# A change to a kernel

A Trainium2 kernel in raw Bass. Each change is traced through the code before it is run; then its result is given, and at the end why.

## The inputs

From the reference program:

~~~python
D_MODEL = 1024
BATCH = 1
SEQ = 256
DEPTH = 2
CHUNK = 64
SB_BLOCK = 128
EPS = 1e-6
GLA_HEADS = 4
GLA_HEAD_K = 64
GLA_HEAD_V = 128
GLA_DK = GLA_HEADS * GLA_HEAD_K
GLA_DV = GLA_HEADS * GLA_HEAD_V
GLA_GATE_RANK = 16
GLA_GATE_NORMALIZER = 16.0
SB_HEADS = 8
SB_HEAD_DIM = 64
SB_D = SB_HEADS * SB_HEAD_DIM
MIX_WIDTH = GLA_DV + SB_D
IN_WIDTH = 2 * GLA_DK + 2 * GLA_DV + GLA_GATE_RANK + 3 * SB_D
CONV_WIDTH = 31
D_FF = -(-8 * D_MODEL // (3 * 256)) * 256
N_EVEN = (DEPTH + 1) // 2
N_ODD = DEPTH // 2
DEPTH_2 = 1
RET_HEADS = 4
RET_QK_DIM = 256
RET_V_DIM = 256
RET_QK = RET_HEADS * RET_QK_DIM
RET_V = RET_HEADS * RET_V_DIM
POOL_WINDOWS = (2, 4, 8, 16)
POOL_GROUPS = 4
POOL_GROUP_DIM = 256
POOL_WIDTH = POOL_GROUPS * POOL_GROUP_DIM
N_BRANCH = 2
IN_WIDTH_2 = 2 * RET_QK + 2 * RET_V + POOL_WIDTH + N_BRANCH * D_MODEL
D_FF_2 = 2816
ROPE_BASE = 10000.0
NORM_EPS = 1e-6
FFN_RES_WEIGHT = 0.5
_drawn_inputs = setup_inputs
def setup_inputs(seed=0):
    out = dict(first_inputs(seed))
    for name, value in second_inputs(seed + 1).items():
        if name != "x":
            out[name + "_2"] = value
    return out
def setup_inputs(seed=0):
    import zlib
    import numpy as np
    out = dict(_drawn_inputs(seed))
    spreads = {}
    factors = {'hy_sb_q_norm': 4.607,
     'hy_sb_k_norm': 5.044,
     'cv_b_pw1': 5.343,
     'cv_ln_b': 5.667,
     'cv_b_pw2': 3.514,
     'norm_ffn1_2': 8.0,
     'norm_mix_2': 5.706,
     'gate_bias_2': 8.0,
     'pool_scale_2': 25.351,
     'norm_ffn2_2': 29.088,
     'norm_final_2': 8.269}
    for name, (base, spread) in spreads.items():
        noise = np.random.default_rng([zlib.crc32(name.encode()), seed]).standard_normal(out[name].shape)
        drawn = base * np.exp(spread * noise) if base else spread * noise
        out[name] = __import__('jax').numpy.asarray(drawn.astype(out[name].dtype))
    for name, factor in factors.items():
        out[name] = (out[name] * factor).astype(out[name].dtype)
    return out
~~~

## The kernel

This version passes the check below. Parts that the changes do not touch are left out, as marked.

~~~python
from contextlib import ExitStack
import concourse.bass as bass
from concourse import mybir
P = 128
D = 1024
T = 256
FC = 11
FAST = 8
UC = 2048
R = 4
S = 4
PIECES = {0: 4, 1: 2, 2: 2}
# ... lines 13 to 25 left out
class Signals:
# ... lines 27 to 36 left out
    def up(self, name, *key, by=1):
        n = self.made[name] = self.made.get(name, 0) + by
        if key:
            assert self.counting or self.value[name, key] == n
            self.value[name, key] = n
        return self.sem(name), by
    def at(self, name, *key):
        name, key = self.same.get((name, key), (name, key))
        if self.counting:
            return self.sem(name), self.value.get((name, key), 1)
        return self.sem(name), self.value[name, key]
    def last(self, name):
        return self.sem(name), self.made[name]
    def alias(self, name, key, other, other_key):
        self.same[name, key] = other, other_key
class Banks:
    def __init__(self, signals):
        self.s, self.of, self.before = signals, {}, {}
# ... lines 55 to 58 left out
        self.of[key], self.before[key] = b, self.uses[b]
# ... lines 60 to 78 left out
        self.engine, self.met = engine, {}
    def wait_ge(self, sem, value):
        if self.met.get(sem.name, 0) < value:
            self.met[sem.name] = value
            self.engine.wait_ge(sem, value)
# ... lines 84 to 88 left out
def build(nc, xin, wst, wg, wg2, cst, par, brow, cosin, rmask, pmat, dft, w_dw, b_dw, out):
    NU = wst.shape[0]
    assert NU == sum(UNITS.values())
    with ExitStack() as ctx:
        def sb(name, shape, dt=F32):
            return ctx.enter_context(nc.sbuf_tensor(name, shape, dt))
        sig = Signals(nc, ctx)
        banks = Banks(sig)
        raw = sb("raw", [P, R, UC])
        whi = sb("whi", [P, S, UC], F32R)
        wlo = sb("wlo", [P, S, UC], F32R)
# ... lines 100 to 134 left out
            if len(shape) > 1:
                v = v.rearrange(f"p ({' '.join(names)}) -> p {' '.join(names)}",
                                **{c: s for c, s in zip(names, shape)})
            return v
        def tcols(t):
            return slice(P * t, P * t + P)
        def halves(b):
            return ps[b][:, :].rearrange("p (k c) -> p k c", k=2)
        ident = const("ident")
        U, n = {}, 0
        for name, count in UNITS.items():
            U[name] = n
            n += count
        def lo_at(v):
            return sig.at("lo", v)
        def hi(e, q, v):
            if v < NU:
                q.wait_ge(*sig.at("raw%d" % (v % R), v))
                if v >= S:
                    q.wait_ge(*sig.at("used", v - S))
                e.copy(whi[:, v % S, :], raw[:, v % R, :]).then_inc(*sig.up("hi", v))
        def lo(e, q, v):
            if v < NU:
                q.wait_ge(*sig.at("hi", v))
                if v >= S:
                    q.wait_ge(*sig.at("used", v - S))
# ... lines 161 to 166 stand in the diff
            q.wait_ge(*sig.at(f"raw{v}_{k}", v, k))
            s, cols = piece(v, n, k)
            e.copy(whi[:, s, cols], raw[:, s, cols]).then_inc(*sig.up("hi_piece", v, k))
        def lo_piece(e, q, v, n, k):
            s, cols = piece(v, n, k)
            q.wait_ge(*sig.at("hi_piece", v, k))
            e.tensor_tensor(wlo[:, s, cols], raw[:, s, cols], whi[:, s, cols].bitcast(F32),
                            ALU.subtract).then_inc(*sig.up("lo_piece", v, k))
            if k == n - 1:
                sig.alias("lo", (v,), "lo_piece", (v, k))
        def lo_quarter(e, q, v, k, ready="hi"):
            q.wait_ge(*sig.at(ready, v))
            if v >= S:
                q.wait_ge(*sig.at("used", v - S))
            cols = slice(UC // 4 * k, UC // 4 * k + UC // 4)
            e.scalar_tensor_tensor(out=wlo[:, v % S, cols], in0=raw[:, v % R, cols], scalar=1.0,
                                   in1=whi[:, v % S, cols].bitcast(F32), op0=ALU.mult,
                                   op1=ALU.subtract).then_inc(*sig.up("lo", v) if k == 3 else sig.up("lo_quarter", v, k))
        def hi_half(e, q, v, k):
            q.wait_ge(*sig.at("raw%d" % (v % R), v))
            if v in fast_units:
                q.wait_ge(*sig.at("mixed", v, 1))
            if v >= S:
                q.wait_ge(*sig.at("used", v - S))
            cols = slice(UC // 2 * k, UC // 2 * k + UC // 2)
            e.copy(whi[:, v % S, cols], raw[:, v % R, cols]).then_inc(*sig.up("hi", v) if k else sig.up("hi_half", v))
        def mm3(e, o, ah, al, bh, bl, start, stop, skip=False):
            e.matmul(o, ah, bh, start=start, stop=False, skip_group_check=skip)
            e.matmul(o, ah, bl, start=False, stop=False, skip_group_check=skip)
            return e.matmul(o, al, bh, start=False, stop=stop, skip_group_check=skip)
        def mm(e, o, a, b, start=True, stop=True, skip=False):
            return e.matmul(o, a, b, start=start, stop=stop, skip_group_check=skip)
        def tr(e, o, i):
            return e.transpose(o, i, ident[0:i.shape[0], 0:i.shape[0]])
        def h_at(stage, t, half):
            if stage is None:
                return sig.at(f"x{t}{half}", 0)
            if stage == "bp2":
                return sig.at("h_bias", t, half)
            return banks.emptied("acc", stage, t, half)
        def turn_x(e, q, name, after, t, half, src=None, to="x", ready=None):
            b = banks.take_turn(to, name, t, half)
            q.wait_ge(*banks.room(to, name, t, half))
            q.wait_ge(*(ready or h_at(after, t, half)))
            src = h[:, t, :] if src is None else src
            for i in range(4):
                k = 4 * half + i
                last = tr(e, ps[b][:, 128 * i:128 * i + 128], src[:, 128 * k:128 * k + 128])
            last.then_inc(*banks.full(to, name, t, half))
        def quarter(e, q, key, u, t, j, b, lh, ll, ready):
            if j == 0:
# ... lines 218 to 223 stand in the diff
                s = (u + j) % S
                last = mm3(e, ps[b][:, :], lh[:, kk, tcols(t)], ll[:, kk, tcols(t)], whi[:, s, 512 * k:512 * k + 512],
                           wlo[:, s, 512 * k:512 * k + 512], kk == 0, kk == 7)
            if j == 1:
                last.then_inc(*banks.full(key, t))
                if t == 1:
                    sig.alias("used", (u + 1,), f"full{b}", (key, t))
            elif t == 1:
                last.then_inc(*sig.up("used", u))
        def x_of(name):
            return lambda t, j: banks.emptied("x", name, t, j)
        def chunk(e, q, key, u, ready, bank=(4, 5), lh=xh, ll=xl):
            for t in range(2):
                for j in range(2):
                    quarter(e, q, key, u, t, j, bank[t], lh, ll, ready)
        def out_part(e, q, stage, u, t, k0, lh, ll, acc, first=False, last=False, high=None, low=None):
            q.wait_ge(*(sig.at("hi", u) if low else lo_at(u)))
            if first:
                for half in range(2):
                    banks.take(acc[half], "acc", stage, t, half)
                    q.wait_ge(*banks.room("acc", stage, t, half))
            parts = [(k, half, slice(1024 * k + 512 * half, 1024 * k + 512 * half + 512)) for k in range(2)
                     for half in range(2)]
            if low:
                q.wait_ge(*high)
                for k, half, c in parts:
                    mm(e, ps[acc[half]][:, :], lh[:, k0 + k, tcols(t)], whi[:, u % S, c], first and k == 0, False)
                q.wait_ge(*low)
                for k, half, c in parts:
                    mm(e, ps[acc[half]][:, :], ll[:, k0 + k, tcols(t)], whi[:, u % S, c], False, False)
                q.wait_ge(*lo_at(u))
                for k, half, c in parts:
                    end = mm(e, ps[acc[half]][:, :], lh[:, k0 + k, tcols(t)], wlo[:, u % S, c], False, False)
            else:
                for k, half, c in (sorted(parts, key=lambda x: x[1]) if last and stage == "n2" and t == 1 else parts):
                    end = mm3(e, ps[acc[half]][:, :], lh[:, k0 + k, tcols(t)], ll[:, k0 + k, tcols(t)],
                              whi[:, u % S, c], wlo[:, u % S, c], first and k == 0, last and k == 1)
                    if (last and stage == "n2") and t == 1 and k == 1 and half == 0:
                        end.then_inc(*banks.full("acc", stage, t, 0))
            if last:
                end.then_inc(*banks.full("acc", stage, t, 1))
                if t == 1:
                    sig.alias("used", (u,), f"full{acc[1]}", ("acc", stage, t, 1))
            elif t == 1:
                end.then_inc(*sig.up("used", u))
# ... lines 269 to 271 left out
        def norm_act(e, q, name, after, t, x_free=None):
# ... lines 273 to 275 left out
        def norm_half_act(e, q, name, t, half, x_free=None):
# ... lines 277 to 280 left out
            for i in range(4):
                k = 4 * half + i
                last = e.activation(xh[:, k, tcols(t)], ps[b][:, 128 * i:128 * i + 128], ACT.Copy, bias=0.0,
                                    scale=parm(name, k))
            last.then_inc(*sig.up("xh", name, t, half))
        def norm_square(e, q, name, after, t):
# ... lines 287 to 290 left out
            e.activation(junk, h[:, t, :], ACT.Square, bias=0.0, scale=1.0,
# ... lines 292 to 301 left out
        def norm_var(e, q, name, t):
            q.wait_ge(*sig.at("sumsq", name, t))
            e.tensor_scalar(rstd[:, t:t + 1], ss[:, t:t + 1], 1.0 / D, EPS, ALU.mult,
                            ALU.add).then_inc(*sig.up("var", name, t))
# ... lines 306 to 314 left out
        def residual(e, q, stage, before, t, acc, combined=None):
            q.wait_ge(*banks.filled("acc", stage, t, 1))
            for half in range(2):
                cols = slice(512 * half, 512 * half + 512)
                q.wait_ge(*(sig.at("combined", combined, t, half) if combined else h_at(before, t, half)))
                e.tensor_tensor(h[:, t, cols], ps[acc[half]][:, :], h[:, t, cols], ALU.add).then_inc(*banks.empty("acc", stage, t, half))
        def split_turned_act(e, q, to, name, t, half, dh, gain=None, y_free=None):
# ... lines 322 to 325 left out
            if gain is None:
                a = e.activation(dh[:, 4 * half:4 * half + 4, tcols(t)],
                                 ps[b][:, :].rearrange("p (k c) -> p k c", k=4), ACT.Copy, bias=0.0, scale=1.0)
            else:
                for i in range(4):
                    a = e.activation(dh[:, 4 * half + i, tcols(t)], ps[b][:, 128 * i:128 * i + 128], ACT.Copy, bias=0.0,
# ... lines 332 to 358 left out
        fast_units = [ff_down(U[x[0]], j) for x in FF.values() for j in range(FAST)]
# ... lines 360 to 369 left out
        def tensor_fast(e, q, f, u, j, products):
            s = u % S
            b11, t1, b21, b22 = (slice(512 * k, 512 * k + 512) for k in range(4))
            for p in products:
# ... lines 374 to 384 left out
                else:
                    wh, wl = whi[:, s, at], wlo[:, s, at]
# ... lines 387 to 389 left out
                elif p == 6:
                    last.then_inc(*sig.up("used", u))
            if j == FAST - 1 and 6 in products:
                sig.alias("used", (u,), "full6", ("fast", f, 6))
        def tensor_ffn(e, q, f):
            units, weight, before, following, _ = FF[f]
            u0 = U[units]
# ... lines 397 to 422 left out
            sig.alias("x_free", (f,), "full5", (f"{f}_in{FC - 1}", 1))
# ... lines 424 to 437 left out
            sig.alias("y_free", (f,), "full3", ("acc", f, 1, 1))
        def scalar_gate_ffn(e, q, f, j, t):
# ... lines 440 to 444 left out
            e.activation(sil[:, t, :], ps[banks.of[key, t]][:, 0:256], ACT.Silu, bias=0.0,
                         scale=rstd[:, t:t + 1]).then_inc(*sig.up("sil", f, j, t))
        def scalar_hidden(e, q, f, j):
            q.wait_ge(*banks.filled("hid", f, j))
            q.wait_ge(*sig.at("used", ff_down(U[FF[f][0]], FAST - 2 if j < FAST + 2 else FAST - 1)))
            k0 = 2 * (j % 4)
            e.activation(yh[:, k0:k0 + 2, :], halves(banks.of["hid", f, j]), ACT.Copy, bias=0.0,
                         scale=1.0).then_inc(*sig.up("yh", f, j))
        def scalar_turned(e, q, f, j):
# ... lines 454 to 460 left out
            e.activation(turned, ps[banks.of["hid", f, j]][:, :].rearrange("p (k c) -> p k c", k=4), ACT.Copy, bias=0.0,
                         scale=1.0).then_inc(*banks.empty("hid", f, j))
            q.wait_ge(*banks.emptied("hid", f, j))
            if j >= 2:
                q.wait_ge(*sig.at("used", ff_down(U[FF[f][0]], j - 2)))
# ... lines 466 to 471 left out
        def scalar_mixed(e, q, f, j):
            v = ff_down(U[FF[f][0]], j)
            q.wait_ge(*sig.at("mixed", v, 3))
            q.wait_ge(*(sig.at("used", ff_down(U[FF[f][0]], j - 1)) if j else sig.at("y_free", FF[f][4])))
            e.copy(mixh, mix).then_inc(*sig.up("mixed_hi", v))
        def scalar_ffn(e, q, f):
            units, weight, before, following, _ = FF[f]
            u0 = U[units]
# ... lines 480 to 505 left out
            e.activation(fastw[0], ps[FAST_BANK[0]][:, :], ACT.Copy, bias=0.0, scale=1.0).then_inc(*banks.empty("fast", f, 0))
# ... lines 507 to 530 left out
        def vector_gate_ffn(e, q, f, j, t):
# ... lines 532 to 538 left out
                    e.tensor_scalar(scale, rstd[:, t:t + 1], weight, None, ALU.mult).then_inc(*sig.up("scale", f, t))
# ... lines 540 to 546 left out
            sig.alias("hid", (f, j, t), f"empty{b}", (key, t))
        def vector_hidden(e, q, f, j):
            k0 = 2 * (j % 4)
            q.wait_ge(*sig.at("yh", f, j))
            e.tensor_tensor(yl[:, k0:k0 + 2, :], halves(banks.of["hid", f, j]), yh[:, k0:k0 + 2, :].bitcast(F32),
                            ALU.subtract).then_inc(*banks.empty("hid", f, j))
            sig.alias("yl", (f, j), f"empty{banks.of['hid', f, j]}", ("hid", f, j))
# ... lines 554 to 561 left out
        def vector_mix(e, q, f, j):
            v = ff_down(U[FF[f][0]], j)
            b11, b12, b21, b22 = (raw[:, v % R, 512 * k:512 * k + 512] for k in range(4))
            t3 = mix[:, 1, :]
            q.wait_ge(*sig.at("raw%d" % (v % R), v))
# ... lines 567 to 574 left out
        def vector_mix_rest(e, q, f, j):
            v = ff_down(U[FF[f][0]], j)
            b12, b21, b22 = (raw[:, v % R, 512 * k:512 * k + 512] for k in range(1, 4))
# ... lines 578 to 582 left out
        def vector_mixed(e, q, f, j):
            v = ff_down(U[FF[f][0]], j)
            q.wait_ge(*sig.at("mixed_hi", v))
            e.tensor_tensor(mixl, mix, mixh.bitcast(F32), ALU.subtract).then_inc(*sig.up("mixed_lo", v))
        def vector_combine(e, q, f, steps):
# ... lines 588 to 596 left out
            for step in steps:
                if step == 0:
                    q.wait_ge(*banks.filled("fast", f, 1))
                    o = part(0, 0)
                    e.tensor_tensor(o, product(1), o, ALU.add).then_inc(*banks.empty("fast", f, 1))
                if step == 1:
# ... lines 603 to 605 left out
                    e.tensor_tensor(o, o, c0, ALU.add).then_inc(*sig.up("combined", f, 0, 0))
                    q.wait_ge(*sig.at("combined", f, 0, 0))
                    q.wait_ge(*banks.filled("fast", f, 5))
                    e.tensor_tensor(c0, product(5), c0, ALU.add).then_inc(*banks.empty("fast", f, 5))
                    q.wait_ge(*banks.emptied("fast", f, 5))
                    q.wait_ge(*banks.filled("fast", f, 6))
                    e.tensor_tensor(c1, product(6), c0, ALU.add).then_inc(*banks.empty("fast", f, 6))
                if step == 2:
                    q.wait_ge(*banks.emptied("fast", f, 6))
                    q.wait_ge(*banks.filled("fast", f, 4))
                    e.tensor_tensor(c0, product(4), c0, ALU.add).then_inc(*sig.up("v"))
                    o = part(1, 0)
                    e.tensor_tensor(o, o, c1, ALU.add).then_inc(*sig.up("v"))
                    o = part(1, 1)
                    e.tensor_tensor(o, o, c1, ALU.add).then_inc(*sig.up("v"))
                    q.wait_ge(*sig.last("v"))
                    o = part(0, 1)
                    e.tensor_tensor(o, o, c0, ALU.add).then_inc(*sig.up("v"))
# ... lines 624 to 626 left out
                    sig.alias("combined", (f, 1, 0), f"empty{FAST_BANK[3]}", ("fast", f, 3))
                    o = part(1, 1)
                    e.tensor_tensor(o, product(4), o, ALU.add).then_inc(*banks.empty("fast", f, 4))
                    sig.alias("combined", (f, 1, 1), f"empty{FAST_BANK[4]}", ("fast", f, 4))
# ... lines 631 to 633 left out
                    e.tensor_tensor(o, product(2), o, ALU.add).then_inc(*banks.empty("fast", f, 2))
                    sig.alias("combined", (f, 0, 1), f"empty{FAST_BANK[2]}", ("fast", f, 2))
        def vector_ffn(e, q, f):
            units, weight, before, following, _ = FF[f]
            u0 = U[units]
# ... lines 639 to 703 left out
        def gpsimd_ffn(e, q, f):
# ... lines 705 to 707 left out
            for j in range(FAST):
# ... lines 709 to 712 left out
                e.tensor_tensor(s1, a21, a22, ALU.add).then_inc(*sig.up("sum1", f, j))
# ... lines 714 to 751 left out
        def scalar_heads(e, q, name, t):
# ... lines 753 to 756 left out
            e.activation(sqn[:, t, :], ps[banks.of[name, t]][:, :], ACT.Copy, bias=0.0,
                         scale=rstd[:, t:t + 1]).then_inc(*banks.empty(name, t))
        def vector_heads(e, q, name, t):
# ... lines 760 to 764 left out
            e.tensor_reduce(s8, tp.rearrange("p (h d) -> p h d", h=8), AXX, ALU.add).then_inc(*sig.up("v"))
            q.wait_ge(*sig.last("v"))
            e.tensor_scalar(s8, s8, 1.0 / 64, EPS, ALU.mult, ALU.add).then_inc(*sig.up("heads_var", name, t))
# ... lines 768 to 776 left out
        def scalar_heads_turned(e, q, name, t):
# ... lines 778 to 780 left out
            e.activation(HEADS[name][0][:, :, tcols(t)],
                         ps[banks.of["turned", name, t]][:, :].rearrange("p (k c) -> p k c", k=4), ACT.Copy, bias=0.0,
                         scale=gq8 if name == "sq" else parm("gk")).then_inc(*banks.empty("turned", name, t))
        def scalar_plain(e, q, name, t):
            q.wait_ge(*banks.filled(name, t))
            e.activation(PLAIN[name][:, t, :], ps[4 + t][:, :], ACT.Copy, bias=0.0,
# ... lines 787 to 802 left out
        def scalar_gate_rank(e, q):
            q.wait_ge(*banks.filled("glT"))
            q.wait_ge(*sig.last("sumsq"))
            e.activation(glT, ps[banks.of["glT",]][:, 0:256], ACT.Copy, bias=0.0, scale=1.0).then_inc(*banks.empty("glT"))
# ... lines 807 to 814 left out
        def vector_gate_log(e, q):
# ... lines 816 to 818 left out
            for t in range(2):
                q.wait_ge(*sig.at("rstd", "mix0", t))
                d = e.scalar_tensor_tensor(out=la[:, t, :], in0=ps[b][:, 256 * t:256 * t + 256], scalar=rstd[:, t:t + 1],
                                           in1=bg, op0=ALU.mult, op1=ALU.add)
            d.then_inc(*banks.empty("gate_log"))
        def scalar_gate_log(e, q):
# ... lines 825 to 827 left out
            e.activation(e1, la2, ACT.Abs, bias=0.0, scale=1.0).then_inc(*sig.up("a"))
            q.wait_ge(*sig.last("a"))
            e.activation(e1, e1, ACT.Exp, bias=0.0, scale=-1.0).then_inc(*sig.up("a"))
            q.wait_ge(*sig.last("a"))
            e.activation(e1, e1, ACT.Ln, bias=1.0, scale=1.0).then_inc(*sig.up("gate_ln", 0))
# ... lines 833 to 850 left out
        def scalar_decays(e, q):
            q.wait_ge(*banks.filled("rest"))
            q.wait_ge(*sig.at("log_a", 0))
            e.activation(e1, ps[banks.of["rest",]][:, :], ACT.Exp, bias=0.0, scale=1.0 / 16).then_inc(*banks.empty("rest"))
            q.wait_ge(*banks.filled("decay"))
            e.activation(st[:, 24:32], ps[banks.of["decay",]][:, 0:8], ACT.Exp, bias=0.0,
# ... lines 857 to 873 left out
        def scalar_z_scores(e, q, i):
# ... lines 875 to 880 left out
            e.activation(w, ps[i % 2][:, 0:384], ACT.Abs, bias=0.0, scale=1.0).then_inc(*sig.up("a"))
            q.wait_ge(*sig.last("a"))
            e.activation(w, w, ACT.Exp, bias=0.0, scale=-1.0).then_inc(*sig.up("a"))
            q.wait_ge(*sig.last("a"))
            e.activation(w, w, ACT.Ln, bias=1.0, scale=1.0).then_inc(*sig.up("z_ln", i))
# ... lines 886 to 919 left out
        def vector_z_between(e, q, i):
            ls, kp, w = zbufs[i % 2]
            q.wait_ge(*banks.filled("between", i))
            e.tensor_tensor(w, ls, ps[i % 2][:, 0:384], ALU.add).then_inc(*banks.empty("between", i))
        def scalar_z_between(e, q, i):
            w = zbufs[i % 2][2]
            q.wait_ge(*banks.emptied("between", i))
            e.activation(w, w, ACT.Exp, bias=0.0, scale=1.0).then_inc(*sig.up("z_exp", i))
# ... lines 928 to 947 left out
        def scalar_z_values(e, q, g):
            q.wait_ge(*banks.filled("sb", g))
            e.activation(yh[:, 4 + 2 * g:6 + 2 * g, :], halves(2 + g), ACT.Copy, bias=0.0,
# ... lines 951 to 966 left out
        def scalar_turn_q(e, q):
            q.wait_ge(*banks.filled("gqT"))
            e.activation(gqT, ps[banks.of["gqT",]][:, :].rearrange("p (j c) -> p j c", j=2), ACT.Copy, bias=0.0,
# ... lines 970 to 989 left out
        def vector_state(e, q, n):
# ... lines 991 to 1000 left out
            for g in range(2):
                rr, cc = slice(64 * g, 64 * g + 64), slice(P * g, P * g + P)
                for j in range(2):
# ... lines 1004 to 1006 left out
                    else:
                        d = e.scalar_tensor_tensor(out=cur[rr, j, cc], in0=prev[rr, j, cc],
                                                   scalar=st[rr, 24 + 4 * j + n:25 + 4 * j + n], in1=uu, op0=ALU.mult,
                                                   op1=ALU.add)
# ... lines 1011 to 1022 left out
        def scalar_queried(e, q, t):
            q.wait_ge(*banks.filled("queried", t))
            e.activation(mixn[:, t, 0:512], ps[banks.of["queried", t]][:, :], ACT.Copy, bias=0.0,
                         scale=1.0).then_inc(*banks.empty("queried", t))
        def vector_gla_square(e, q, t):
# ... lines 1028 to 1034 left out
            e.tensor_reduce(s4, tp.rearrange("p (h d) -> p h d", h=4), AXX, ALU.add).then_inc(*sig.up("v"))
            q.wait_ge(*sig.last("v"))
            e.tensor_scalar(s4, s4, 1.0 / 128, EPS, ALU.mult, ALU.add).then_inc(*sig.up("gla_var", t))
# ... lines 1038 to 1059 left out
        def tensor_low(e, q, t, j, ks):
            for k in ks:
                q.wait_ge(*sig.at("lo_piece", j, first_piece(j, k)))
                last = mm(e, ps[2 + t][:, :], xh[:, 4 * j + k, tcols(t)], wlo[:, j, 512 * k:512 * k + 512], False, j == 1 and k == 3)
            return last
        def tensor_hybrid(e, q):
# ... lines 1066 to 1093 left out
            tensor_low(e, q, 1, 0, (2, 3)).then_inc(*sig.up("used", 0))
# ... lines 1095 to 1101 left out
            sig.alias("used", (1,), "full3", ("sq", 1))
            u = U["sk"]
# ... lines 1104 to 1109 left out
            u = U["sv"]
# ... lines 1111 to 1119 left out
            u = U["gqk"]
# ... lines 1121 to 1132 left out
            u = U["gv"]
# ... lines 1134 to 1145 left out
            u = U["gr"]
# ... lines 1147 to 1155 left out
            sig.alias("x_free", ("mix0",), "full5", ("gr", 1))
            tensor_queried(e, q, 1)
            u = U["hout"]
# ... lines 1159 to 1174 left out
            sig.alias("y_free", ("mix0",), "full0", ("acc", "hy", 1, 1))
        def scalar_hybrid(e, q):
# ... lines 1177 to 1253 left out
            for t in range(2):
                q.wait_ge(*banks.emptied("gr", t))
                e.activation(srn[:, t, :], srn[:, t, :], ACT.Silu, bias=0.0, scale=1.0).then_inc(*sig.up("gr_silu", t))
# ... lines 1257 to 1440 left out
        def vector_glu_sum(e, q, j, t):
# ... lines 1442 to 1446 left out
            if (j, t) == (3, 1):
                e.scalar_tensor_tensor(out=glu[:, t, 256:512], in0=ps[4 + t][:, 256:512], scalar=rstd[:, t:t + 1],
                                       in1=bp1[:, 512 * j + 256:512 * j + 512], op0=ALU.mult,
                                       op1=ALU.add).then_inc(*sig.up("last_gate", 0))
                e.scalar_tensor_tensor(out=glu[:, t, 0:256], in0=ps[4 + t][:, 0:256], scalar=rstd[:, t:t + 1],
                                       in1=bp1[:, 512 * j:512 * j + 256], op0=ALU.mult,
                                       op1=ALU.add).then_inc(*banks.empty("pw1", j, t))
            else:
                e.scalar_tensor_tensor(out=glu[:, t, :], in0=ps[4 + t][:, :], scalar=rstd[:, t:t + 1],
                                       in1=bp1[:, 512 * j:512 * j + 512], op0=ALU.mult,
                                       op1=ALU.add).then_inc(*banks.empty("pw1", j, t))
# ... lines 1458 to 1466 left out
        def scalar_glu(e, q, j, t):
            q.wait_ge(*(sig.at("last_gate", 0) if (j, t) == (3, 1) else banks.emptied("pw1", j, t)))
            e.activation(glu[:, t, 256:512], glu[:, t, 256:512], ACT.Sigmoid, bias=0.0,
# ... lines 1470 to 1545 left out
        def vector_imag(e, q, c):
# ... lines 1547 to 1552 left out
            e.tensor_tensor(im, im, other, ALU.add).then_inc(*sig.up("imag", c))
# ... lines 1554 to 1605 left out
        def vector_moments(e, q, t):
# ... lines 1607 to 1610 left out
            e.tensor_scalar(mv[:, 2 * t + 1:2 * t + 2], mv[:, 2 * t + 1:2 * t + 2], EPS, None,
                            ALU.add).then_inc(*sig.up("ln_var", t))
# ... lines 1613 to 1621 left out
        def scalar_normed(e, q, t, c):
# ... lines 1623 to 1627 left out
            e.activation(xn[:, t, at:at + n], ps[conv_bank(t, c)][:, 0:n], ACT.Identity, bias=st[:, 88 + t:89 + t],
# ... lines 1629 to 1639 left out
        def scalar_silu(e, q, t, c):
# ... lines 1641 to 1644 left out
            if (t, c) == (0, 1):
                for g in range(2):
                    q.wait_ge(*banks.filled("freq", 2, g))
                for k in (0, 1):
                    d = e.activation(yh[:, k, tcols(0)], ps[b][:, P * k:P * k + P], ACT.Silu, scale=parm("ln_g", k),
                                     bias=parm("ln_b", k))
                d.then_inc(*sig.up("act_hi", 0, 1))
                for k in (0, 1):
                    d = e.activation(act[:, k, tcols(0)], ps[b][:, P * k:P * k + P], ACT.Silu, scale=parm("ln_g", k),
                                     bias=parm("ln_b", k))
                d.then_inc(*sig.up("first_act", 0))
                return
            for k in (c - 1, c):
                d = e.activation(act[:, k, tcols(t)], ps[b][:, P * (k % 4):P * (k % 4) + P], ACT.Silu,
                                 scale=parm("ln_g", k), bias=parm("ln_b", k))
# ... lines 1660 to 1674 left out
        def tensor_conv(e, q):
            x = x_of("mix1")
            for j in range(4):
                u = U["pw1"] + 2 * j
                for t in range(2):
                    banks.take(4 + t, "pw1", j, t)
                    for i in range(2):
# ... lines 1682 to 1685 left out
                        s = (u + i) % S
                        for k in range(4):
                            kk = 4 * i + k
                            last = mm3(e, ps[4 + t][:, :], xh[:, kk, tcols(t)], xl[:, kk, tcols(t)],
                                       whi[:, s, 512 * k:512 * k + 512], wlo[:, s, 512 * k:512 * k + 512], kk == 0, kk == 7)
                        if i == 1:
                            last.then_inc(*banks.full("pw1", j, t))
                        elif t == 1:
                            last.then_inc(*sig.up("used", u))
# ... lines 1695 to 1699 left out
                sig.alias("used", (u + 1,), "full5", ("pw1", j, 1))
            sig.alias("x_free", ("mix1",), "full5", ("pw1", 3, 1))
# ... lines 1702 to 1714 left out
            u = U["pw2"]
# ... lines 1716 to 1733 left out
            sig.alias("y_free", ("mix1",), "full3", ("acc", "cv", 1, 1))
        def scalar_conv(e, q):
            u = U["pw1"]
# ... lines 1737 to 1760 left out
            u = U["pw2"]
# ... lines 1762 to 1765 left out
        def vector_conv(e, q):
            u = U["pw1"]
# ... lines 1768 to 1831 left out
            u = U["pw2"]
# ... lines 1833 to 1838 left out
        def gpsimd_conv(e, q):
            norm_pool(e, q, "mix1", 1)
            q.wait_ge(*sig.at("ld_bp2", 0))
            for t in range(2):
                for half in range(2):
# ... lines 1844 to 1847 left out
                    e.tensor_tensor(h[:, t, cols], h[:, t, cols], bp2[:, cols], ALU.add).then_inc(*sig.up("h_bias", t, half))
# ... lines 1849 to 1865 left out
        R0 = U["p"]
        RACC = ((2, 3), (0, 1))
        RU = {"p0": R0, "p1": R0 + 2, "g10": R0 + 4, "g11": R0 + 6, "pw": R0 + 8, "v0": R0 + 9, "pu0": R0 + 11,
              "pu1": R0 + 13, "v1": R0 + 15, "q0": R0 + 17, "k0": R0 + 19, "q1": R0 + 21, "k1": R0 + 23, "gr0": R0 + 25,
# ... lines 1870 to 1882 left out
        def scalar_pooled(e, q, g):
            q.wait_ge(*banks.filled("pooled", g))
            q.wait_ge(*sig.at("y_free", "n1"))
            e.activation(yh[:, 2 * g:2 * g + 2, :], halves(banks.of["pooled", g]), ACT.Copy, bias=0.0,
# ... lines 1887 to 1891 left out
        def scalar_copied(e, q, key, j, t):
            q.wait_ge(*banks.filled(key, t))
            q.wait_ge(*sig.at("rstd", "nm", t))
            if key in ("v0", "v1"):
                q.wait_ge(*banks.filled("pooled", 3))
            e.activation(vn[:, t, 512 * j:512 * j + 512], ps[banks.of[key, t]][:, :], ACT.Copy, bias=0.0,
                         scale=rstd[:, t:t + 1]).then_inc(*banks.empty(key, t))
        def vector_gate(e, q, which, j, t):
# ... lines 1900 to 1906 left out
            e.scalar_tensor_tensor(out=dst[:, t, 512 * j:512 * j + 512], in0=ps[4 + t][:, :], scalar=rstd[:, t:t + 1],
                                   in1=gb[:, 1024 * which + 512 * j:1024 * which + 512 * j + 512], op0=ALU.mult,
                                   op1=ALU.add).then_inc(*banks.empty(key, t))
        def scalar_gate(e, q, which, j, t):
            g = (merged if which else sig0)[:, t, 512 * j:512 * j + 512]
            q.wait_ge(*banks.emptied(f"g{which}{j}", t))
            e.activation(g, g, ACT.Sigmoid, bias=0.0, scale=1.0).then_inc(*sig.up("gate_sig", which, j, t))
# ... lines 1914 to 1918 left out
        def vector_merge(e, q, j, t):
# ... lines 1920 to 1925 left out
            e.tensor_tensor(m, m, s, ALU.add).then_inc(*sig.up("merged", j, t))
        def scalar_pool_out(e, q):
            for g in range(4):
                q.wait_ge(*banks.filled("pw", g))
                for k in (2 * g, 2 * g + 1):
                    a = e.activation(yh[:, k, :], ps[g][:, 256 * (k % 2):256 * (k % 2) + 256], ACT.Copy, bias=0.0,
# ... lines 1932 to 1941 left out
        def vector_rotary(e, q, key, before, t):
# ... lines 1943 to 1947 left out
            def turned(out_, x_, by):
                return e.scalar_tensor_tensor(out=out_, in0=x_, scalar=r, in1=by, op0=ALU.mult, op1=ALU.mult)
# ... lines 1950 to 1964 left out
            e.tensor_tensor(o[:, :, 1, :], o[:, :, 1, :], w, ALU.add).then_inc(*sig.up("rotated", key, t))
# ... lines 1966 to 1972 left out
        def scalar_rotary_turn(e, q, key, t):
# ... lines 1974 to 1976 left out
            e.activation((qT if key[0] == "q" else kT)[:, :, tcols(t)],
                         ps[banks.of["rot", key, t]][:, :].rearrange("p (k c) -> p k c", k=4), ACT.Copy, bias=0.0,
# ... lines 1979 to 2012 left out
        def scalar_ret_norm(e, q, j):
            for t in range(2):
                q.wait_ge(*banks.filled("pv", 1, j))
                e.activation(vn[:, t, 512 * j:512 * j + 512], ps[2 + t][:, :], ACT.Copy, bias=0.0,
# ... lines 2017 to 2019 left out
        def vector_ret_norm(e, q, j):
            for t in range(2):
# ... lines 2022 to 2028 left out
                e.tensor_reduce(s2, r.rearrange("p (h d) -> p h d", h=2), AXX, ALU.add).then_inc(*sig.up("v"))
                q.wait_ge(*sig.last("v"))
                e.tensor_scalar(s2, s2, 1.0 / 256, EPS, ALU.mult, ALU.add).then_inc(*sig.up("ret_var", j, t))
# ... lines 2032 to 2037 left out
        def scalar_ret_gate(e, q, j, t):
# ... lines 2039 to 2041 left out
            q.wait_ge(*sig.at("rotated", "k1", 1))
            e.activation(gt, ps[4 + t][:, :], ACT.Silu, bias=0.0, scale=rstd[:, t:t + 1]).then_inc(*banks.empty(f"gr{j}", t))
# ... lines 2044 to 2048 left out
        def tensor_ret(e, q):
# ... lines 2050 to 2072 left out
            for g in range(4):
# ... lines 2074 to 2076 left out
                for dd in range(2):
                    for cc in range(2):
                        c = 512 * g + 256 * cc + P * dd
                        last = mm3(e, ps[g][:, 256 * dd:256 * dd + 256], whi[:, u % S, c:c + P], wlo[:, u % S, c:c + P],
                                   yh[:, 2 * g + cc, :], yl[:, 2 * g + cc, :], cc == 0, cc == 1)
                last.then_inc(*banks.full("pw", g))
            sig.alias("used", (u,), "full3", ("pw", 3))
# ... lines 2084 to 2086 left out
            sig.alias("y_free", ("pool",), "full1", ("pu1", 1))
            chunk(e, q, "v1", RU["v1"], x)
            chunk(e, q, "q0", RU["q0"], x)
            tensor_rotary_turn(e, q, "q0", 0)
            quarter(e, q, "k0", RU["k0"], 0, 0, 4, xh, xl, x)
            quarter(e, q, "k0", RU["k0"], 0, 1, 4, xh, xl, x)
            tensor_rotary_turn(e, q, "q0", 1)
            quarter(e, q, "k0", RU["k0"], 1, 0, 5, xh, xl, x)
            quarter(e, q, "k0", RU["k0"], 1, 1, 5, xh, xl, x)
            tensor_rotary_turn(e, q, "k0", 0)
            quarter(e, q, "q1", RU["q1"], 0, 0, 4, xh, xl, x)
            quarter(e, q, "q1", RU["q1"], 0, 1, 4, xh, xl, x)
            tensor_rotary_turn(e, q, "k0", 1)
            quarter(e, q, "q1", RU["q1"], 1, 0, 5, xh, xl, x)
            tensor_ret_scores(e, q, 0)
            tensor_ret_scores(e, q, 1)
            quarter(e, q, "q1", RU["q1"], 1, 1, 5, xh, xl, x)
            tensor_ret_values(e, q, 0)
            tensor_ret_values(e, q, 1)
            tensor_rotary_turn(e, q, "q1", 0)
            quarter(e, q, "k1", RU["k1"], 0, 0, 4, xh, xl, x)
            quarter(e, q, "k1", RU["k1"], 0, 1, 4, xh, xl, x)
            tensor_rotary_turn(e, q, "q1", 1)
            quarter(e, q, "k1", RU["k1"], 1, 0, 5, xh, xl, x)
            quarter(e, q, "k1", RU["k1"], 1, 1, 5, xh, xl, x)
            tensor_rotary_turn(e, q, "k1", 0)
            quarter(e, q, "gr0", RU["gr0"], 0, 0, 4, xh, xl, x)
            quarter(e, q, "gr0", RU["gr0"], 0, 1, 4, xh, xl, x)
            tensor_rotary_turn(e, q, "k1", 1)
# ... lines 2116 to 2129 left out
            sig.alias("x_free", ("nm",), "full5", ("g01", 1))
# ... lines 2131 to 2137 left out
            sig.alias("y_free", ("ret",), "full1", ("ru1", 1))
# ... lines 2139 to 2153 left out
            out_part(e, q, "ret", u + 3, 1, 6, xh, xl, RACC[1], last=True)
        def scalar_ret(e, q):
            norm_act(e, q, "nm", "n1", 1)
            hi(e, q, R0 + 3)
            for j in range(2):
                for t in range(2):
                    scalar_copied(e, q, f"p{j}", j, t)
                    hi(e, q, RU[f"p{j}"] + 4 + t)
            scalar_pooled(e, q, 0)
            scalar_gate(e, q, 1, 0, 0)
            scalar_pooled(e, q, 1)
            hi(e, q, RU["g10"] + 4)
            scalar_pooled(e, q, 2)
            scalar_gate(e, q, 1, 0, 1)
            scalar_pooled(e, q, 3)
            hi(e, q, RU["g10"] + 5)
            for t in range(2):
                scalar_gate(e, q, 1, 1, t)
                hi(e, q, RU["g11"] + 4 + t)
            scalar_pool_out(e, q)
            hi(e, q, RU["pw"] + 4)
            for t in range(2):
                scalar_copied(e, q, "v0", 0, t)
                hi(e, q, RU["v0"] + 4 + t)
            for j in range(2):
                for t in range(2):
# ... lines 2180 to 2200 stand in the diff
            scalar_rotary_turn(e, q, "k1", 1)
            hi(e, q, RU["gr0"] + 4)
            scalar_ret_gate(e, q, 0, 1)
            scalar_ret_norm(e, q, 1)
            hi(e, q, RU["gr0"] + 5)
            scalar_ret_gate(e, q, 1, 0)
            split_turned_act(e, q, "y", "ret", 0, 0, yh, None, sig.at("y_free", "pool"))
            hi(e, q, RU["gr1"] + 4)
            split_turned_act(e, q, "y", "ret", 1, 0, yh)
            scalar_ret_gate(e, q, 1, 1)
            hi(e, q, RU["gr1"] + 5)
            scalar_gate(e, q, 0, 0, 0)
            split_turned_act(e, q, "y", "ret", 0, 1, yh)
            hi(e, q, RU["g00"] + 4)
            split_turned_act(e, q, "y", "ret", 1, 1, yh)
            scalar_gate(e, q, 0, 0, 1)
            hi(e, q, RU["g00"] + 5)
            for t in range(2):
                scalar_gate(e, q, 0, 1, t)
                hi(e, q, RU["g01"] + 4 + t)
            hi(e, q, RU["ru0"] + 4)
            hi(e, q, RU["ru0"] + 5)
            split_turned_act(e, q, "x", "merge", 0, 0, xh, None, sig.at("x_free", "nm"))
            hi(e, q, RU["ru1"] + 4)
            split_turned_act(e, q, "x", "merge", 1, 0, xh)
            hi(e, q, RU["ru1"] + 5)
# ... lines 2227 to 2230 left out
            norm_act(e, q, "n2", "ret", 0, banks.filled("acc", "ret", 0, 1))
            hi(e, q, RU["out"] + 6)
        def vector_ret(e, q):
            norm_dve(e, q, "nm", 1)
            lo(e, q, R0 + 3)
            for j in range(2):
                for t in range(2):
                    lo(e, q, RU[f"p{j}"] + 4 + t)
            vector_pooled(e, q, 0)
            vector_gate(e, q, 1, 0, 0)
            vector_pooled(e, q, 1)
            lo(e, q, RU["g10"] + 4)
            vector_pooled(e, q, 2)
            vector_gate(e, q, 1, 0, 1)
            vector_pooled(e, q, 3)
            lo(e, q, RU["g10"] + 5)
            for t in range(2):
                vector_gate(e, q, 1, 1, t)
                lo(e, q, RU["g11"] + 4 + t)
            vector_pool_out(e, q)
            lo(e, q, RU["pw"] + 4)
            lo(e, q, RU["v0"] + 4)
            lo(e, q, RU["v0"] + 5)
            for j in range(2):
                for t in range(2):
# ... lines 2256 to 2276 stand in the diff
            vector_ret_scores(e, q, 3)
            vector_ret_gate(e, q, 0, 1)
            vector_ret_norm(e, q, 1)
            lo(e, q, RU["gr0"] + 5)
            vector_ret_gate(e, q, 1, 0)
            split_turned_dve(e, q, "y", "ret", 0, 0, yh, yl)
            lo(e, q, RU["gr1"] + 4)
            split_turned_dve(e, q, "y", "ret", 1, 0, yh, yl)
            vector_ret_gate(e, q, 1, 1)
            lo(e, q, RU["gr1"] + 5)
            vector_gate(e, q, 0, 0, 0)
            split_turned_dve(e, q, "y", "ret", 0, 1, yh, yl)
            lo(e, q, RU["g00"] + 4)
            split_turned_dve(e, q, "y", "ret", 1, 1, yh, yl)
            vector_gate(e, q, 0, 0, 1)
            lo(e, q, RU["g00"] + 5)
            for t in range(2):
                vector_gate(e, q, 0, 1, t)
                lo(e, q, RU["g01"] + 4 + t)
            for t in range(2):
                vector_merge(e, q, 0, t)
                lo(e, q, RU["ru0"] + 4 + t)
            vector_merge(e, q, 1, 0)
            split_turned_dve(e, q, "x", "merge", 0, 0, xh, xl)
            lo(e, q, RU["ru1"] + 4)
            split_turned_dve(e, q, "x", "merge", 1, 0, xh, xl)
            vector_merge(e, q, 1, 1)
            lo(e, q, RU["ru1"] + 5)
            for t in range(2):
                split_turned_dve(e, q, "x", "merge", t, 1, xh, xl)
            lo(e, q, RU["out"] + 4)
            lo(e, q, RU["out"] + 5)
            residual(e, q, "ret", "n1", 0, RACC[0])
            norm_dve(e, q, "n2", 0)
            residual(e, q, "ret", "n1", 1, RACC[1])
# ... lines 2312 to 2318 stand in the diff
        LEFT = 640
        fin = ar(0, 1024)
        res = ar(1024, 2, D)
        def scalar_out(e, q):
            norm_square(e, q, "out", "n2", 0)
            q.wait_ge(*sig.at("rstd", "out", 0))
            q.wait_ge(*sig.at("gained_first", 0))
            e.activation(res[:, 0, :], res[:, 0, :], ACT.Copy, bias=0.0, scale=rstd[:, 0:1]).then_inc(*sig.up("out", 0))
            for half in range(2):
                q.wait_ge(*h_at("n2", 1, half))
                q.wait_ge(*(sig.at("sumsq", "out", 0) if half == 0 else sig.at("mean_half", 0)))
                e.activation(junk[:, 512 * half:512 * half + 512], h[:, 1, 512 * half:512 * half + 512], ACT.Square, bias=0.0,
                             scale=1.0 / 32, accum_out=ms[:, half:half + 1]).then_inc(*sig.up("mean_half", half))
            q.wait_ge(*sig.at("rstd", "out", 1))
            q.wait_ge(*sig.at("gained", 1, 1))
            e.activation(res[:, 1, LEFT:D], res[:, 1, LEFT:D], ACT.Copy, bias=0.0,
                         scale=rstd[:, 1:2]).then_inc(*sig.up("out_right", 1))
            q.wait_ge(*sig.at("out_right", 1))
            e.dma_start(out[1][:, LEFT:D], res[:, 1, LEFT:D]).then_inc(*sig.up("stored_right", 1, by=16))
        def vector_out(e, q):
            q.wait_ge(*sig.at("ld_fin", 0))
            for half in range(2):
                q.wait_ge(*h_at("n2", 0, half))
            e.tensor_tensor(res[:, 0, :], h[:, 0, :], fin, ALU.mult).then_inc(*sig.up("gained_first", 0))
            norm_var(e, q, "out", 0)
            for half in range(2):
# ... lines 2345 to 2347 left out
                e.tensor_tensor(h[:, 1, cols], ps[ACC[1][half]][:, :], h[:, 1, cols],
                                ALU.add).then_inc(*banks.empty("acc", "n2", 1, half))
# ... lines 2350 to 2354 left out
            e.tensor_scalar(rstd[:, 1:2], ms[:, 0:1], ms[:, 1:2], EPS, ALU.add, ALU.add).then_inc(*sig.up("var", "out", 1))
# ... lines 2356 to 2358 left out
        def sync_program(e, q):
            def load(dst, src, name, key=0):
                e.dma_start(dst, src).then_inc(*sig.up(name, key, by=16))
            def load_x(t, half):
                load(h[:, t, 512 * half:512 * half + 512], xin[t][half], f"x{t}{half}")
            def load_piece(v, n, k):
                s, cols = piece(v, n, k)
                src = wst[v][P // n * k:P // n * k + P // n, :].rearrange("a (b c) -> (a b) c", b=n)
                e.dma_start(raw[:, v, cols], src).then_inc(*sig.up(f"raw{v}_{k}", v, k, by=16))
# ... lines 2368 to 2377 left out
            load_piece(1, 2, 1)
            load_piece(2, 2, 0)
            load_piece(2, 2, 1)
            load(raw[:, 3, :], wst[3], "raw3", 3)
            load(wgr, wg, "ld_wg")
            load(kc[:, P:NKW], cst[:, P:NKW], "ld_const")
            load(wg2s, wg2, "ld_wg2")
            load(bg, brow["b_gate"], "ld_bg")
            for v in range(R, NU):
                if v == U["ff0"] + 9:
                    q.wait_ge(*sig.at("y_free", "mix0"))
                    load(wk_raw[0:96, :], w_dw, "ld_w_dw")
                    load(ar(11008, 1728), dft, "ld_dft")
                if v == U["ff0"] + 12:
                    load(spec[64:65, 2, :], b_dw, "ld_b_dw")
                if v == U["ff0"] + 31:
                    q.wait_ge(*sig.at("used", ff_down(U["ff0"], FAST - 1)))
                    load(bp1, brow["b_pw1"], "ld_bp1")
                if v == U["pw1"] + 2:
                    for t in range(2):
                        for half in range(2):
                            q.wait_ge(*sig.at("combined", "ffn0", t, half))
                    load(bp2, brow["b_pw2"], "ld_bp2")
                if v == R0 + 4:
                    q.wait_ge(*sig.at("used", ff_down(U["ffa"], FAST - 1)))
                    load(gb, brow["gate_bias"], "ld_gb")
# ... lines 2404 to 2409 stand in the diff
            load(fin, brow["norm_final"], "ld_fin")
            q.wait_ge(*sig.at("out", 0))
            e.dma_start(out[0], res[:, 0, :]).then_inc(*sig.up("stored", 0, by=16))
            q.wait_ge(*sig.at("out_left", 1))
            e.dma_start(out[1][:, 0:LEFT], res[:, 1, 0:LEFT]).then_inc(*sig.up("stored", 1, by=16))
            q.wait_ge(*sig.at("stored", 1))
            q.wait_ge(*sig.at("stored_right", 1))
        def tensor_program(e, q):
            tensor_hybrid(e, q)
            tensor_ffn(e, q, "ffn0")
            tensor_conv(e, q)
            tensor_ffn(e, q, "ffn1")
            tensor_ffn(e, q, "n1")
            tensor_ret(e, q)
            tensor_ffn(e, q, "n2")
        def scalar_program(e, q):
            scalar_hybrid(e, q)
            scalar_ffn(e, q, "ffn0")
            scalar_conv(e, q)
            scalar_ffn(e, q, "ffn1")
            scalar_ffn(e, q, "n1")
            scalar_ret(e, q)
            scalar_ffn(e, q, "n2")
            scalar_out(e, q)
        def vector_program(e, q):
            vector_hybrid(e, q)
# ... lines 2436 to 2610 left out
~~~

## The check

Each version is built for the chip and then run in the instruction-level simulator with its race detector on. The run must end, and the outputs must be finite and agree with the reference within bounds. A version can fail by a data race, a semaphore race, a deadlock, NaN or inf, wrong values, a read of memory that it has not written, or a refusal by the build. The simulator fills memory that was never written with NaN and refuses most reads of bytes that still belong to an earlier tile.

## Change 1, to the kernel above

~~~diff
--- before.py
+++ after.py
@@ -161,6 +161,15 @@
                 e.scalar_tensor_tensor(out=wlo[:, v % S, :], in0=raw[:, v % R, :], scalar=1.0,
                                        in1=whi[:, v % S, :].bitcast(F32), op0=ALU.mult,
                                        op1=ALU.subtract).then_inc(*sig.up("lo", v))
+        by_dma = [U["p"] + n for n in (20, 22, 24, 26, 28)]
+        def negated(e, q, v):
+            q.wait_ge(*sig.at("raw%d" % (v % R), v))
+            q.wait_ge(*sig.at("used", v - S))
+            e.activation(wlo[:, v % S, :], raw[:, v % R, :], ACT.Copy, bias=0.0, scale=-1.0).then_inc(*sig.up("negated", v))
+        def added(e, q, v):
+            q.wait_ge(*sig.at("negated", v))
+            e.dma_start(wlo[:, v % S, :], raw[:, v % R, :], accum_op=ALU.add).then_inc(*sig.up("added%d" % (v % S), v, by=16))
+            sig.alias("lo", (v,), "added%d" % (v % S), (v,))
         def piece(v, n, k):
             return v, slice(UC // n * k, UC // n * (k + 1))
         def hi_piece(e, q, v, n, k):
@@ -218,6 +227,8 @@
                 banks.take(b, key, t)
                 q.wait_ge(*banks.room(key, t))
             q.wait_ge(*ready(t, j))
+            if u + j in by_dma:
+                q.wait_ge(*sig.at("hi", u + j))
             for k in range(4):
                 q.wait_ge(*(sig.at("lo_piece", u + j, k // 2) if u + j in PIECES else lo_at(u + j)))
                 kk = 4 * j + k
@@ -2180,21 +2191,27 @@
                     hi(e, q, RU[f"pu{j}"] + 4 + t)
             for t in range(2):
                 scalar_copied(e, q, "v1", 1, t)
+                if t:
+                    negated(e, q, RU["v1"] + 5)
                 hi(e, q, RU["v1"] + 4 + t)
             hi(e, q, RU["q0"] + 4)
+            negated(e, q, RU["q0"] + 5)
             hi(e, q, RU["q0"] + 5)
             scalar_rotary_turn(e, q, "q0", 0)
             scalar_rotary_turn(e, q, "q0", 1)
             hi(e, q, RU["k0"] + 4)
+            negated(e, q, RU["k0"] + 5)
             hi(e, q, RU["k0"] + 5)
             scalar_rotary_turn(e, q, "k0", 0)
             scalar_rotary_turn(e, q, "k0", 1)
             hi(e, q, RU["q1"] + 4)
+            negated(e, q, RU["q1"] + 5)
             hi(e, q, RU["q1"] + 5)
             scalar_ret_norm(e, q, 0)
             scalar_rotary_turn(e, q, "q1", 0)
             scalar_rotary_turn(e, q, "q1", 1)
             hi(e, q, RU["k1"] + 4)
+            negated(e, q, RU["k1"] + 5)
             hi(e, q, RU["k1"] + 5)
             scalar_rotary_turn(e, q, "k1", 0)
             scalar_ret_gate(e, q, 0, 0)
@@ -2256,21 +2273,21 @@
                     vector_pool_up(e, q, j, t)
                     lo(e, q, RU[f"pu{j}"] + 4 + t)
             lo(e, q, RU["v1"] + 4)
-            lo(e, q, RU["v1"] + 5)
             for key, before in (("q0", None), ("k0", "q0")):
                 for t in range(2):
                     vector_rotary(e, q, key, before, t)
-                    lo(e, q, RU[key] + 4 + t)
+                    if t == 0:
+                        lo(e, q, RU[key] + 4)
             vector_rotary(e, q, "q1", "k0", 0)
             lo(e, q, RU["q1"] + 4)
             vector_ret_scores(e, q, 0)
             vector_ret_scores(e, q, 1)
             vector_rotary(e, q, "q1", "k0", 1)
-            lo(e, q, RU["q1"] + 5)
             vector_ret_norm(e, q, 0)
             for t in range(2):
                 vector_rotary(e, q, "k1", "q1", t)
-                lo(e, q, RU["k1"] + 4 + t)
+                if t == 0:
+                    lo(e, q, RU["k1"] + 4)
             vector_ret_gate(e, q, 0, 0)
             lo(e, q, RU["gr0"] + 4)
             vector_ret_scores(e, q, 2)
@@ -2312,7 +2329,10 @@
             lo(e, q, RU["out"] + 6)
         def gpsimd_ret(e, q):
             norm_pool(e, q, "nm", 1)
+            for key in ("v1", "q0", "k0", "q1"):
+                added(e, q, RU[key] + 5)
             gpsimd_ret_norm(e, q, 0)
+            added(e, q, RU["k1"] + 5)
             gpsimd_ret_norm(e, q, 1)
             norm_pool(e, q, "n2", 0)
         ms = st[:, 84:86]
@@ -2404,6 +2424,8 @@
                     load(cosn.rearrange("p a b c -> p (a b c)"), cosin, "ld_cs")
                     load(rm.rearrange("p a b -> p (a b)"), rmask, "ld_rm")
                     load(pm.rearrange("p a b -> p (a b)"), pmat, "ld_pm")
+                if v - R in by_dma:
+                    q.wait_ge(*sig.at("hi", v - R))
                 q.wait_ge(*lo_at(v - R))
                 load(raw[:, v % R, :], wst[v], "raw%d" % (v % R), v)
             q.wait_ge(*sig.at("used", ff_down(U["ffb"], FAST - 1)))
~~~

### Trace

1. The hunks in order.
 - Hunk 1 adds `by_dma` = U["p"] + 20, 22, 24, 26, 28. `negated` is a ScalarE write of `wlo` from `raw` with scale -1. `added` is an accumulating DMA from `raw` into `wlo`. New semaphores are `negated` and `added%d`, and `lo` is aliased to the latter.
 - Hunk 2 adds a wait on `hi` in `quarter` for those units.
 - Hunk 3 places five `negated` calls in `scalar_ret`.
 - Hunk 4 removes five `lo` calls from `vector_ret`.
 - Hunk 5 places five `added` calls in `gpsimd_ret`, four before `gpsimd_ret_norm(…, 0)` and one after it.
 - Hunk 6 adds a wait on `hi` in the sync load loop.

2. Do the unit numbers agree? RU gives v1 = R0+15, q0 = R0+17, k0 = R0+19, q1 = R0+21, k1 = R0+23. Adding 5 gives 20, 22, 24, 26, 28, the list exactly. The removed vector calls are v1+5, q0+5 and k0+5 (the t = 1 trips), q1+5, and k1+5 (t = 1). Every unit loses one `lo` and gains one `negated` and one `added`.

3. Does the arithmetic give zero? `wlo` gets -raw, and raw is then added. `wlo` is declared `F32R`, as is `whi`, and `hi` makes the high part merely by `e.copy(whi…, raw…)`, so the rounding happens on the write to that dtype. The activation with scale -1.0 therefore stores -hi, provided rounding is symmetric in sign, as round-to-nearest is. Adding `raw` gives raw - hi, the value the vector `lo` made from `raw` and `whi` with `ALU.subtract`. The result lands in an `F32R` tile in both versions. The formula holds.

4. Is the DMA legal? Source `raw` is fp32 (the helper's default, `F32`) and destination `wlo` is float32r. The Trainium skill's DMA page says that a float32r destination always casts, and that both cast and accumulate belong to DMAs issued from GpSimd. `added` is called only from `gpsimd_ret`, so the queue is the right one. Both ends are SBUF. The access is [128, 2048] with a contiguous last dim of 8192 bytes; each element is named once, and dim 0 is the partitions. That page gives a CCE limit of 2048 elements, and a row has exactly 2048. Whether accumulate and cast may be combined in one DMA, the Trainium skill does not say; this stays an open risk of refusal.

5. Is the accumulate beside another access of the same bytes? The DMA page warns that nothing holds the destination during the accumulate.
 - Earlier writer: `negated`, which `added` awaits through `sig.at("negated", v)`, an increment on the activation itself.
 - Earlier readers: matmuls of unit v-4, covered by `q.wait_ge(*sig.at("used", v - S))` in `negated`, and transitively for GpSimd.
 - Later reader: `quarter`, through `lo_at(u + j)`, now the `added` semaphore.
 - Later writer: unit v+4 in that slot, after `used` of v, which follows the matmuls.
 For v = R0+20 the prior unit is R0+16, the second of v1; its `used` is the alias on full5 after t = 1, set in `quarter`. The matmuls finish in order, so t = 0 is covered.

6. Is the source stable? The load for v+4 into the slot of `raw` waits `lo_at(v - R)`, which is now the DMA's completion. That completion follows `negated`'s read. It no longer implies that `hi` has read `raw`, because `hi` follows `negated` on ScalarE. The added `if v - R in by_dma: q.wait_ge(*sig.at("hi", v - R))` restores that. The same gap exists for the reader of `whi`: unit 20 is the second of k0, 22 of q1, 24 of k1 and 26 of gr0, each reached as j = 1 of `quarter`, where the new `hi` wait stands. The gr1 calls, which use unit 28, are among lines left out.

7. Can two DMAs meet one wait? Units 20, 24 and 28 share one slot, 22 and 26 the slot two further on. Values are 16, 32, 48 and 16, 32. The DMA page warns against two in flight on one semaphore. `negated(24)` waits `used(20)`, which needs matmuls that waited on `added(20)` being 16. `added(24)` comes after that, so only one is in flight. The same chain orders 22 and 26, and 24 and 28. The increment is `by=16`, a multiple of 16 as a DMA requires.

8. Does the bookkeeping resolve? `up(name, v, by=16)` stores key (v,), and `alias("lo", (v,), …, (v,))` matches `at`. The sync and tensor programs ask for it possibly before `added` runs, but `at` returns a placeholder while `self.counting`. `lo_piece` aliases have the same shape. `lo` values are recounted without the removed calls.

9. Can GpSimd block? First trip: `added(20)` needs `negated(20)`, placed directly before `hi(20)` with the same waits on `raw` and `used(16)`, so ScalarE gains no new blocking point. Middle trip: `added(26)` precedes `gpsimd_ret_norm(…, 0)`. `negated(26)` needs `used(22)`, from `quarter(e, q, "q1", RU["q1"], 1, 1, …)`, which runs before `tensor_ret_values`. On ScalarE it comes before `scalar_ret_norm(e, q, 0)`, so nothing printed before it depends on the first ret norm. Last trip: `added(28)` needs `used(24)`, the end of k1. That lies behind the q1 turns and possibly behind `vector_ret_norm(e, q, 0)` on VectorE, whose GpSimd part is issued before `added(28)`. `gpsimd_ret_norm(…, 1)` follows, while `scalar_ret_norm(e, q, 1)` stands after `negated(28)` on ScalarE. No cycle closes.

10. Do the removed `lo` calls take a needed wait with them? Each had waited `hi(v)` and `used(v - S)` on VectorE. `wait_ge` skips only values already recorded, so a later explicit wait is emitted anew. What remains is an implied order, for example q1 rotary to `vector_ret_norm`, where lines 2022 to 2028, 1943 to 1947 and 1950 to 1964 are left out. The printed neighbours name their own events: `scalar_ret_gate` waits `rotated` and `vector_rotary` receives `before`. No lost order is visible.

11. Space: no tile is added, and three semaphore names are added; the current total cannot be formed. The ScalarE operands are SBUF to SBUF with immediate scale and bias, which is legal.

12. Weighing: the riskiest new access is the read-modify-write of `wlo`, closed before by `sig.at("negated", v)` and after by the `lo` alias in `quarter`. The separated `hi` order is closed by the two new waits. Remaining doubts are a build refusal of accumulate with a float32r destination, and an implicit order hidden in unprinted lines. The forecast is a pass.

Verdict before the run: it passes the check (chance of passing: 73 in 100).

### Result

The version passed the check. It also gave the right result on a Trainium2 chip.

## Why change 1 passed

A near version failed with a data race:

~~~text
RaceCondition: Single-core race (core 0)
WRITE(raw) without proper synchronization with prior op READ(raw) which is Activation instruction #627, but this WRITE is only synchronized with Activation instructions through #626. The current op is SDMA packets on HWDGE queue of SP (qSPDynamicHW) engines 0,1,2,3,4,5,6,7,8,9,10,11,12,13,14,15 (#174 on engine 0).
Prior Instruction I-8061 : ACT TensorCopy out=[dt.float32r@whi_set+6144:[[8192, 128], [1, 2048]]] in=[dt.float32@raw_set+6144:[[8192, 128], [1, 2048]]]  update:S[hi]++1
[cut]
~~~

From that version to this one:

~~~diff
--- before.py
+++ after.py
@@ -162,4 +162,5 @@
                                        in1=whi[:, v % S, :].bitcast(F32), op0=ALU.mult,
                                        op1=ALU.subtract).then_inc(*sig.up("lo", v))
+        by_dma = [U["p"] + n for n in (20, 22, 24, 26, 28)]
         def negated(e, q, v):
             q.wait_ge(*sig.at("raw%d" % (v % R), v))
@@ -227,4 +228,6 @@
                 q.wait_ge(*banks.room(key, t))
             q.wait_ge(*ready(t, j))
+            if u + j in by_dma:
+                q.wait_ge(*sig.at("hi", u + j))
             for k in range(4):
                 q.wait_ge(*(sig.at("lo_piece", u + j, k // 2) if u + j in PIECES else lo_at(u + j)))
@@ -2422,4 +2425,6 @@
                     load(rm.rearrange("p a b -> p (a b)"), rmask, "ld_rm")
                     load(pm.rearrange("p a b -> p (a b)"), pmat, "ld_pm")
+                if v - R in by_dma:
+                    q.wait_ge(*sig.at("hi", v - R))
                 q.wait_ge(*lo_at(v - R))
                 load(raw[:, v % R, :], wst[v], "raw%d" % (v % R), v)
~~~

The place most likely to break is the order of `hi` against the next users of its slots. Before the change, `lo(v)` on VectorE waited `sig.at("hi", v)`, so anyone who waited `lo_at(v)` also knew that `hi(v)` had read `raw` and written `whi`. For the five units, `lo` now means the end of the accumulating DMA. That DMA waits only `sig.at("negated", v)`, and `negated` stands before `hi` on ScalarE. Thus `q.wait_ge(*lo_at(v - R))` no longer covers `hi`.

The near version's message shows this: an SP load writes `raw` while the Activation instruction #627, the copy from `raw_set+6144` to `whi_set+6144` that updates `hi`, is ordered only through #626. #626 is likely `negated`. The lines that differ add `if v - R in by_dma:` with a wait on `hi` before the load, which closes the named pair.

The twin wait in `quarter` closes the same gap for the matmuls that read `whi`; no run shows that race alone (not run). The accumulate itself is ordered by the code: `used` of `v - S` before `negated`, `negated` before the DMA, and the full 16 before the readers. The rule that a dependent access must wait on the completion semaphore comes from the DMA skill page.

The trace in hindsight. The forecast was right. Step 6 decided it: it says that the DMA's completion "no longer implies that `hi` has read `raw`", names the added wait, and finds the same gap for `whi`. The near version's message confirms the `raw` half.

Step 4 left open whether accumulate and a cast to float32r may go in one DMA; the build, the simulator and the chip run settle that for this DMA. Step 10 rested on left-out lines for an order once implied by the removed `lo` calls; the race detector found none missing here. Step 6 likewise left the gr1 calls unseen, and step 9 left `gpsimd_ret_norm` unseen; the run ended without a deadlock.

To carry over. When a completion signal is given a new producer, list the earlier events that the old producer had waited for, and check that each user of the signal still waits for those it relies on, here `hi` before the `raw` slot is reloaded and before `whi` is read.
